# A change to a kernel

A Trainium2 kernel in raw Bass. Each change is traced through the code before it is run; then its result is given, and at the end why.

## The inputs

From the reference program:

~~~python
D_MODEL = 1024
BATCH = 1
SEQ = 512
DEPTH = 2
DEC_BATCH = 8
DEC_SEQ = 4
PAST_LEN = 2048
PAGE_SIZE = 128
N_EVEN = (DEPTH + 1) // 2
N_ODD = DEPTH // 2
CONV_K = 3
EPS = 1e-6
A_WIDTH = D_MODEL // 2
B_HEADS = 8
B_KV_HEADS = 2
B_GROUP = B_HEADS // B_KV_HEADS
B_HEAD_DIM = (D_MODEL // 2) // B_HEADS
WINDOW = 128
AB_SPLITS = [A_WIDTH, 2 * A_WIDTH, 3 * A_WIDTH, 3 * A_WIDTH + B_HEADS * B_HEAD_DIM,
             3 * A_WIDTH + (B_HEADS + B_KV_HEADS) * B_HEAD_DIM]
D_IN_AB = 3 * A_WIDTH + (B_HEADS + 2 * B_KV_HEADS) * B_HEAD_DIM
D_MIX_AB = A_WIDTH + B_HEADS * B_HEAD_DIM
C_HEADS = 8
C_DK = 128
C_DV = D_MODEL // C_HEADS
C_DK_T = C_HEADS * C_DK
C_DV_T = C_HEADS * C_DV
D_IN_C = 2 * C_DK_T + 2 * C_DV_T
HGRN_CHUNK = 64
D_FF = ((8 * D_MODEL // 3 + 255) // 256) * 256
kernel_name = 'hybrid_shortconv_swa_hgrn2_convffn_step'
_drawn_inputs = setup_inputs
def setup_inputs(seed: int = 0) -> dict:
    key = jax.random.key(seed)
    ks = jax.random.split(key, 24)
    f32 = jnp.float32
    def nrm(k, shape, scale=1.0):
        return scale * jax.random.normal(k, shape, f32)
    win_buf = min(WINDOW, PAST_LEN)
    return {
        'x_prompt': nrm(ks[0], (BATCH, SEQ, D_MODEL)),
        'x_sample': nrm(ks[1], (DEC_BATCH, DEC_SEQ, D_MODEL)),
        'state_conv_a': nrm(ks[2], (N_EVEN, DEC_BATCH, CONV_K - 1, A_WIDTH)),
        'cache_swa_k': nrm(ks[3], (N_EVEN, DEC_BATCH, win_buf, B_KV_HEADS, B_HEAD_DIM)),
        'cache_swa_v': nrm(ks[4], (N_EVEN, DEC_BATCH, win_buf, B_KV_HEADS, B_HEAD_DIM)),
        'state_hgrn': nrm(ks[5], (N_ODD, DEC_BATCH, C_HEADS, C_DK, C_DV), 0.3),
        'state_ffn_conv': nrm(ks[6], (DEPTH, DEC_BATCH, CONV_K - 1, D_FF), 0.5),
        'norm_mix_pre': 1.0 + nrm(ks[7], (DEPTH, D_MODEL), 0.02),
        'norm_mix_post': 1.0 + nrm(ks[8], (DEPTH, D_MODEL), 0.02),
        'norm_ffn_pre': 1.0 + nrm(ks[9], (DEPTH, D_MODEL), 0.02),
        'norm_ffn_post': 1.0 + nrm(ks[10], (DEPTH, D_MODEL), 0.02),
        'w_in_ab': nrm(ks[11], (N_EVEN, D_MODEL, D_IN_AB), D_MODEL ** -0.5),
        'conv_a_w': nrm(ks[12], (N_EVEN, CONV_K, A_WIDTH), CONV_K ** -0.5),
        'attn_sinks': nrm(ks[13], (N_EVEN, B_HEADS)),
        'w_out_ab': nrm(ks[14], (N_EVEN, D_MIX_AB, D_MODEL), D_MIX_AB ** -0.5),
        'w_in_c': nrm(ks[15], (N_ODD, D_MODEL, D_IN_C), D_MODEL ** -0.5),
        'hgrn_lb_logits': nrm(ks[16], (DEPTH, C_DK_T)),
        'hgrn_norm_g': 1.0 + nrm(ks[17], (N_ODD, C_DV), 0.02),
        'w_out_c': nrm(ks[18], (N_ODD, C_DV_T, D_MODEL), C_DV_T ** -0.5),
        'w_ffn_up': nrm(ks[19], (DEPTH, D_MODEL, 2 * D_FF), D_MODEL ** -0.5),
        'ffn_conv_w': nrm(ks[20], (DEPTH, CONV_K, D_FF), CONV_K ** -0.5),
        'w_ffn_down': nrm(ks[21], (DEPTH, D_FF, D_MODEL), D_FF ** -0.5),
    }
def setup_inputs(seed=0):
    import zlib
    import numpy as np
    out = dict(_drawn_inputs(seed))
    spreads = {}
    factors = {'norm_ffn_post': 2.914, 'hgrn_norm_g': 5.283}
    for name, (base, spread) in spreads.items():
        noise = np.random.default_rng([zlib.crc32(name.encode()), seed]).standard_normal(out[name].shape)
        drawn = base * np.exp(spread * noise) if base else spread * noise
        out[name] = __import__('jax').numpy.asarray(drawn.astype(out[name].dtype))
    for name, factor in factors.items():
        out[name] = (out[name] * factor).astype(out[name].dtype)
    return out
~~~

## The kernel

This version passes the check below. Parts that the changes do not touch are left out, as marked.

~~~python
from contextlib import ExitStack
import numpy as np
import concourse.bass as bass
from concourse import mybir
F32 = mybir.dt.float32
F32R = mybir.dt.float32r
I32 = mybir.dt.int32
ALU = mybir.AluOpType
ACT = mybir.ActivationFunctionType
AX_X = mybir.AxisListType.X
P = 128
D = 1024
TP, NB, TS = 512, 8, 4
T = TP + NB * TS
H = T // 2
KD = D // P
A_W = 512
CA = A_W // P
WIN = 128
NBLK = TP // WIN
HD = 64
GRP = 4
DFF = 2816
KF = DFF // P
KFH = KF // 2
HEADS = 8
CH = 128
NCH = TP // CH
SPANS = (64, 32, 16, 8)
EPS = 1e-6
F_FLOOR = 2e-9
NEG = -1e30
PHASES = [("in_ab", 18, 8), ("out_ab", 8, 8), ("up0", 2 * KF, 8), ("down0", 2 * KD, KFH),
          ("in_c", 4 * HEADS, 8), ("out_c", 8, 8), ("up1", 2 * KF, 8), ("down1", 2 * KD, KFH)]
UNIT0, TILE0, _n, _t = {}, {}, 0, 0
for _name, _units, _kt in PHASES:
    UNIT0[_name], TILE0[_name] = _n, _t
# ... lines 38 to 44 stand in the diff
V_LB = V_CONVF + 2 * 3 * KF
V_NG = V_LB + 16
V_SINK = V_NG + 1
# ... lines 48 to 50 left out
def gain_col(kind, layer):
    return V_GAIN + (kind * 2 + layer) * KD
def half_of(m):
    n, h = divmod(m, 2)
    kt = [k for name, u, k in PHASES if UNIT0[name] <= n < UNIT0[name] + u][0]
    first = (kt + 1) // 2
    return n, h, (0, first)[h], (first, kt - first)[h]
HALF = (KFH + 1) // 2 * P
class Steps:
    def __init__(self, sem):
        self.sem, self.n = sem, 0
    def mark(self, ins):
        ins.then_inc(self.sem, 1)
        self.n = self.n + 1
    def wait(self, eng):
        eng.wait_ge(self.sem, self.n)
def shape_tables():
# ... lines 68 to 71 left out
    bias = np.where(ok[:, None], -slopes[None, :, None] * dist[:, None], NEG).astype(np.float32)
# ... lines 73 to 91 left out
def build(nc, dram):
    ctx = ExitStack()
    def sb(name, shape, dt=F32, at=ctx):
        return at.enter_context(nc.sbuf_tensor(name, shape, dt))
    def bank(name):
        return ctx.enter_context(nc.psum_tensor(name, [P, 512], F32))
    def sem(name):
        return ctx.enter_context(nc.semaphore(name))
    with ctx:
        x = sb("x", [P, KD, T])
        rstd = sb("rstd", [P, T])
        S = [sb(f"scratch{i}", [P, T]) for i in range(4)]
        vec = sb("vec", [P, NV])
        lb = sb("lb", [P, 8, HEADS])
        eps = sb("eps", [P, 1])
        arrival = sb("arrival", [P, 6])
        ones = sb("ones", [P, P])
        ident = sb("ident", [P, P])
        sp = sb("sp", [P, NB, 2 + TS])
        st_f = sb("st_f", [P, 2, KF, NB, 2])
# ... lines 112 to 129 stand in the diff
                    v_sb = sb("v_sb", [P, T], F32, b)
                    kc = sb("kc", [P, NB, WIN + TS], F32, b)
                    vc = sb("vc", [P, NB, P], F32, b)
# ... lines 133 to 135 left out
                    bias = sb("bias", [P, 8, 2 * WIN], F32, b)
# ... lines 137 to 144 left out
                with ExitStack() as b:
# ... lines 146 to 149 left out
                    AT = sb("AT", [P, TP], F32, b)
# ... lines 151 to 160 left out
                    vbd = sb("vbd", [3 * NB * TS, NB, P], F32R, b)
                    own = sb("own", [3 * NB * TS, NB, P], F32, b)
                    masks = sb("masks", [P, 1 + len(SPANS), CH], I32, b)
# ... lines 164 to 173 stand in the diff
        half_done = sem("half_done")
        cols_done = sem("cols_done")
# ... lines 176 to 181 stand in the diff
        const_a = sem("const_a")
        const_c = sem("const_c")
        state0_in = sem("state0_in")
# ... lines 185 to 189 left out
        h_hi_ready = sem("h_hi_ready")
        h_ready = sem("h_ready")
        x_new = sem("x_new")
# ... lines 193 to 197 left out
        rescaled = sem("rescaled")
# ... lines 199 to 205 left out
        act_step, dve_step, pool_step = sem("act_step"), sem("dve_step"), sem("pool_step")
# ... lines 207 to 212 left out
        names = ("fl_ready", "sig_ready", "ff_ready", "lf_ready", "G_ready", "eG_ready", "qG_ready",
                 "kd_diff", "kd_exp", "kd_ready", "lev_diff", "lev_exp", "lev_ready", "diag_diff", "diag_exp",
                 "diag_ready", "al_done", "al_taken", "u_done", "us_done", "st_ready", "oc_done",
                 "osq_ready", "ostat_done", "ors_ready", "og_ready", "oy_ready", "oy_hi", "oy_lo",
                 "kdT_done", "kdT_hi", "kdT_copied", "v_hi", "v_lo", "vcT_done", "vcT_copied", "vbd_ready", "gn_ready",
                 "sg_ready", "gs_ready", "s0_scaled", "snew_ready", "lb_ready", "lb_done")
# ... lines 219 to 224 stand in the diff
            return ap.rearrange("p (b t) -> p b t", b=NB)
        def later(ap, span):
            return ap.rearrange("p (n a s) -> p n a s", a=2, s=span)[:, :, 1, :]
        R0, R1, R2 = [slice(i * NB * TS, (i + 1) * NB * TS) for i in range(3)]
        def halves_at(t, first):
            return {0: (), 1: (5, 6), 2: ()}.get(t, (t + 4,)) if first else (t + 4,)
        acc_v = [a[:, :, 0:H] for a in acc]
        block = ctx.enter_context(nc.Block())
        @block.sync
        def _(sp_q):
            def unit(name, u, i):
                n, kt_ = UNIT0[name] + u, half_of(2 * UNIT0[name])[3] + half_of(2 * UNIT0[name] + 1)[3]
                if not isinstance(i, int) or n + 4 * i >= 4:
                    sp_q.wait_ge(lo_ready, 2 * (n + 4 * i) - 6)
                src = dram["w_" + name]
# ... lines 240 to 267 left out
        def _(pe):
            def half(m, off, out, moving, kt_base, start, stop, tile_waits=None, ks=None, signal=1):
                n, half_, _, kts = half_of(m + off if isinstance(off, int) else m)
                slot = n % 2
                if ks is None or 0 in ks:
                    pe.wait_ge(lo_ready, m + 1 + off)
                for k in ks or range(kts):
                    cols = slice(half_ * HALF + k * P, half_ * HALF + (k + 1) * P)
                    kk_ = kt_base + k
                    if tile_waits is not None:
                        pe.wait_ge(*tile_waits(kk_))
                    passes = [(w_hi, moving[0]), (w_hi, moving[1]), (w_lo, moving[0])]
                    for q, (w, mv) in enumerate(passes):
                        for t in range(2):
                            mm = pe.matmul(acc[out][:, t, 0:H], w[slot][:, cols], mv[:, kk_, t * H:(t + 1) * H],
# ... lines 283 to 288 stand in the diff
            def last_half(m, moving, kt_base):
                n, half_, _, kts = half_of(m)
                pe.wait_ge(lo_ready, m + 1)
                for t in range(2):
                    for k in range(kts):
                        cols = slice(half_ * HALF + k * P, half_ * HALF + (k + 1) * P)
                        for q, (w, mv) in enumerate([(w_hi, moving[0]), (w_hi, moving[1]), (w_lo, moving[0])]):
                            mm = pe.matmul(acc[1][:, t, 0:H], w[n % 2][:, cols],
                                           mv[:, kt_base + k, t * H:(t + 1) * H],
                                           start=False, stop=k == kts - 1 and q == 2)
                    mm.then_inc((cols_done, half_done)[t], 1)
            def first_pair(name, norm):
                m = 2 * UNIT0[name]
                if TILE0[name]:
                    pe.wait_ge(evac, TILE0[name])
# ... lines 304 to 311 stand in the diff
                    for t in range(2):
                        if src is S[1] and t == 0 and norm % 2:
# ... lines 314 to 320 stand in the diff
            def tile_ready(norm):
                return lambda k: (h_ready, KD * norm + k + 1)
            h = (h_hi, h_lo)
            def values_transposed(part):
                if part == 0:
                    pe.wait_ge(evac, tile("in_ab", 5))
                    for n in range(NBLK):
                        mm = pe.transpose(A[2][:, n * P:(n + 1) * P], v_sb[:, n * P:(n + 1) * P], ident[:])
                else:
                    b0 = 4 * (part - 1)
                    if part == 2:
                        pe.wait_ge(vT_copied, 1)
                    for b in range(4):
                        c = TP + (b0 + b) * TS
                        mm = pe.transpose(A[4 - part][0:TS, b * P:(b + 1) * P], v_sb[:, c:c + TS], ident[:])
                mm.then_inc(vT_done, 1)
            def sample_scores():
# ... lines 338 to 340 left out
                for b in range(NB):
                    r = 32 * (b % 4)
                    mm = pe.matmul(A[b // 4][r:r + 32, 0:WIN + TS], qbd[:, b, :], kc[:, b, :], start=True, stop=True)
                mm.then_inc(s_done, 1)
            def sample_probs_transposed():
                pe.wait_ge(p_ready, 1)
                pe.wait_ge(vT_copied, 3)
                for c in range(2):
                    pe.transpose(A[2][:, c * P:(c + 1) * P], pr_s[:, c, 0:WIN], ident[:])
                    mm = pe.transpose(A[3][0:TS, c * P:(c + 1) * P], pr_s[:, c, WIN:WIN + TS], ident[:])
# ... lines 351 to 359 left out
            def scores(s):
# ... lines 361 to 364 left out
                for j in range(GRP):
                    mm = pe.matmul(A[j // 2][:, (j % 2) * 256 + lo_k:(j % 2) * 256 + 256],
# ... lines 367 to 369 left out
            def probs_transposed(s):
# ... lines 371 to 374 left out
                for c in range(1 if s < 2 else 0, 2):
                    for j in range(GRP):
                        mm = pe.transpose(A[2 + c][:, j * P:(j + 1) * P], pr[s % 2][:, j, c * WIN:(c + 1) * WIN], ident[:])
                mm.then_inc(pT_done, 1)
            def attention_out(s):
                n, g = divmod(s, 2)
                pe.wait_ge(pT_copied, 2 * s + 4)
                first = 1 if n == 0 else 0
                for c in range(first, 2):
                    mm = pe.matmul(A[2][64 * g:64 * g + 64, :], vtok[:, n - 1 + c, 64 * g:64 * g + 64], pT[:, c, :],
                                   start=c == first, stop=c == 1)
                mm.then_inc(o_done, 1)
# ... lines 387 to 395 left out
            first_pair("in_ab", 0)
            pe.wait_ge(const_in, 48)
            for u in range(2, 18):
                pe.wait_ge(evac, u - 1)
                for e in range(2):
                    m = 2 * u + e
# ... lines 402 to 420 stand in the diff
                def up(i, units):
# ... lines 422 to 428 stand in the diff
                    up(i, range(4))
                name = f"down{layer}"
                def down(i, peeled_first):
                    for tile in range(2):
                        pe.wait_ge(evac, TILE0[name] + tile - 1 + 2 * i)
                        for r in range(2):
# ... lines 435 to 445 stand in the diff
                down(KD // 2 - 1, False)
                stats(norm + 1)
            ffn(0)
            def levels(hd, which):
                b = (1, 2, 3, 0, 1)[which]
                lhs, rhs = (E2, E1) if which == 0 else (lev[which - 1], lev[which - 1])
                for c in range(NCH):
                    cs = slice(c * CH, (c + 1) * CH)
                    out, moving = A[b][:, cs], rhs[:, cs]
                    if which:
                        out = A[b][:, c * (CH // 2):(c + 1) * (CH // 2)]
                        moving = later(moving, SPANS[which - 1])
                    mm = pe.matmul(out, lhs[:, cs], moving, start=True, stop=True)
                mm.then_inc(C["al_done"], 1)
            def hgrn_tick(t, prev, cur):
# ... lines 461 to 501 left out
                if cur is not None:
# ... lines 503 to 510 left out
                        pe.wait_ge(evac, tile("in_c", 2) + 4 * cur)
# ... lines 512 to 515 left out
                    if t == 7:
# ... lines 517 to 519 left out
                        for c in range(NCH):
                            mm = pe.matmul(A[2][:, c * P:(c + 1) * P], kt[:, c, :], vt[:, c, :], start=True, stop=True)
                        mm.then_inc(C["u_done"], 1)
            def head(hd, prev, units):
                for u in units:
                    pe.wait_ge(evac, TILE0["in_c"] + u - 1 + 4 * hd)
# ... lines 526 to 532 left out
            def yc_ready(k):
                return (C["oy_lo"], k + 1)
            m = 2 * UNIT0["out_c"]
            for u in range(2):
                pe.wait_ge(evac, TILE0["out_c"] + u - 1)
# ... lines 538 to 549 stand in the diff
            step = Steps(act_step)
            def split(m, off):
                s = m + off if isinstance(off, int) else m
                if s >= 2 * UNITS:
                    return
                n, h_, kt0, kts = half_of(s)
                if h_ == 0:
                    act.wait_ge(raw_ready[n % 4], 16 * ((m // 2) // 4 + 1) + (off * 2))
                if not isinstance(off, int) or s >= 4:
                    act.wait_ge(half_done, m - 3 + off)
                cols = slice(kt0 * P, (kt0 + kts) * P)
                act.copy(w_hi[n % 2][:, h_ * HALF:h_ * HALF + kts * P], raw[n % 4][:, cols]).then_inc(hi_ready, 1)
            def buffer_free(norm, k):
                if not isinstance(k, int) or (KD - 1) * norm + k >= 2:
                    act.wait_ge(sq_added, (KD - 1) * norm - 1 + k)
            def norm_root(norm, out):
# ... lines 566 to 574 stand in the diff
                    act.activation(h_hi[:, k, :], x[:, k, :], ACT.Copy, scale=vec[:, k + col:k + col + 1]
                                   ).then_inc(h_hi_ready, 1)
                    if name == "in_ab" and k < 2:
                        split(2 * k, 0)
                        split(2 * k + 1, 0)
                    if k == (7 if name == "in_ab" else 6):
                        split(2 * UNIT0[name] + 4, 0)
# ... lines 582 to 587 left out
            normed(0, gain_col(MIX_PRE, 0), "in_ab", lambda k: act.wait_ge(x_in[k], 16))
# ... lines 589 to 642 left out
            for m in range(1, 36):
# ... lines 644 to 651 left out
                    act.wait_ge(evac, tile("in_ab", 7 + 3 * c))
# ... lines 653 to 655 left out
                    act.wait_ge(evac, tile("in_ab", 8 + 3 * c))
# ... lines 657 to 659 left out
                if m == 13:
                    act.wait_ge(evac, tile("in_ab", 4))
# ... lines 662 to 671 left out
            def out_tile(count, norm, k, e):
                buffer_free(norm, k)
                act.wait_ge(evac, count)
                act.activation(S[e][:], mix[:, k, :], ACT.Square).then_inc(sq_ready, 1)
            def last_out(norm):
                k = KD - 1
                buffer_free(norm, k)
                act.wait_ge(mix_cols, (norm + 1) // 2)
                act.activation(S[1][:, 0:H], mix[:, k, 0:H], ACT.Square).then_inc(sq_cols, 1)
                act.wait_ge(evac, TILE0[("out_ab", "down0", "out_c", "down1")[norm // 2]] + KD)
                act.activation(S[1][:, H:T], mix[:, k, H:T], ACT.Square).then_inc(sq_ready, 1)
            def out_phase(name, norm):
                for k in range(KD):
# ... lines 685 to 690 stand in the diff
            def boundary(post, pre_kind=None, layer=None, name=None):
                norm_root(post, S[3])
                if post == 3:
# ... lines 694 to 699 left out
                normed(pre, gain_col(pre_kind, layer), name, lambda k: act.wait_ge(x_new, KD * (pre - 1) + 1 + k))
            out_phase("out_ab", 1)
            boundary(1, FFN_PRE, 0, "up0")
            act.wait_ge(stored, 5 * 16)
            def ffn(layer):
                name = f"up{layer}"
                def up(i, s_off, first=False):
                    for u in range(2):
                        pair = CA + KF * layer + u + 2 * i
# ... lines 709 to 721 stand in the diff
                            if t == 2:
# ... lines 723 to 732 stand in the diff
                with act.Fori(1, KF // 2 - 1) as i:
                    up(i, 0)
                up(KF // 2 - 1, 8 * (KF // 2 - 1))
                name = f"down{layer}"
                def down(i, s_off):
                    for e in range(2):
                        last = e == 1 and s_off > 0
# ... lines 740 to 745 stand in the diff
                with act.Fori(0, KD // 2 - 1) as i:
                    down(i, 0)
                act.preload_act_table_set("natural_log_exp_and_others")
                down(KD // 2 - 1, 8 * (KD // 2 - 1))
                if layer == 0:
                    boundary(3, MIX_PRE, 1, "in_c")
# ... lines 752 to 757 left out
            def hgrn_tick(t, prev, cur):
                if prev is not None:
                    if t == 0:
# ... lines 761 to 765 left out
                        act.activation(sg[:], sg[:], ACT.Exp, scale=-1.0).then_inc(C["sg_ready"], 1)
# ... lines 767 to 773 left out
                    if t == 4:
                        act.wait_ge(C["ostat_done"], prev + 1)
                        for z in range(2):
                            step.mark(act.activation(S[3][:, z * H:(z + 1) * H], A[z][:, 0:H], ACT.Ln, bias=eps[:],
                                                       scale=1.0 / P))
# ... lines 779 to 847 left out
        def _(dve):
            step = Steps(dve_step)
            def split(m, off):
# ... lines 851 to 853 left out
                n, h_, kt0, kts = half_of(s)
                dve.wait_ge(hi_ready, m + 1 + off)
                cols, to = slice(kt0 * P, (kt0 + kts) * P), slice(h_ * HALF, h_ * HALF + kts * P)
                dve.tensor_tensor(w_lo[n % 2][:, to], raw[n % 4][:, cols], w_hi[n % 2][:, to], ALU.subtract
                                  ).then_inc(lo_ready, 1)
# ... lines 859 to 864 left out
            def conv(src, w0, w1, count, sample_count):
                dve.wait_ge(tap_ready, count + 1)
# ... lines 867 to 872 left out
                dve.scalar_tensor_tensor(y[:, 2:TP], src[:, 0:TP - 2], w0, y[:, 2:TP], ALU.mult, ALU.add)
                dve.scalar_tensor_tensor(ys, sp[:, :, 0:TS], w0, ys, ALU.mult, ALU.add).then_inc(conv_done, 1)
            dve.wait_ge(vec_in, 16)
            for k in range(KD):
                h_lo_tile(0, k, gain_col(MIX_PRE, 0))
                if k < 2:
# ... lines 879 to 889 stand in the diff
            def lower_bounds_a():
                l0, l1 = [vec[:, V_LB + HEADS * i:V_LB + HEADS * (i + 1)] for i in range(2)]
                step.mark(dve.tensor_tensor(lb[:, 0, :], l0, l1, ALU.max))
# ... lines 893 to 969 left out
            for m in range(3, 36):
                u = m // 2
                if m % 2 and m > 3:
                    dve.wait_ge(half_done, m + 1)
                    src, r2 = acc_v[u % 2], tok2(rstd[:])
                    c, r = divmod(u - 6, 3)
                    if u < 4:
                        dve.scalar_tensor_tensor(tok2(q_sb[:, u, :]), src, HD ** -0.5, r2, ALU.mult, ALU.mult
                                                 ).then_inc(evac, 1)
                    elif u < 6:
                        dve.tensor_tensor(tok2((k_sb, v_sb)[u - 4][:]), src, r2, ALU.mult).then_inc(evac, 1)
                    elif r == 0:
                        if c:
                            dve.wait_ge(g_ready, c)
                        dve.tensor_tensor(tok2(S[0][:]), src, r2, ALU.mult).then_inc(evac, 1)
                    elif r == 1:
                        dve.wait_ge(gate_ready, 2 * c + 1)
                        dve.tensor_tensor(tok2(S[3][:]), src, tok2(S[0][:]), ALU.mult).then_inc(evac, 1)
                    else:
                        dve.wait_ge(gate_ready, 2 * c + 2)
                        dve.tensor_tensor(tok2(S[0][:]), src, tok2(S[1][:]), ALU.mult).then_inc(evac, 1)
# ... lines 991 to 994 left out
                for f in extra.get(m, []):
                    f()
                if m >= 12 and (m - 12) % 6 == 5:
# ... lines 998 to 1006 stand in the diff
                    dve.tensor_copy(mix[:, KD - 1, t * H:(t + 1) * H], acc[1][:, t, 0:H]).then_inc(out, 1)
            def out_phase(name, post):
# ... lines 1009 to 1015 stand in the diff
            def boundary(post, layer, pre_kind=None, pre_layer=None, name=None):
                dve.wait_ge(rstd_ready, 2 * (post + 1))
                pre = (post + 1) // 2
                pg = gain_col(MIX_POST if post % 4 == 1 else FFN_POST, layer)
# ... lines 1020 to 1037 left out
            def ffn(layer):
                name = f"up{layer}"
                def first_unit(t):
                    pair = CA + KF * layer
                    if t == 1:
                        dve.wait_ge(sp_ready, pair)
                        dve.wait_ge(sq_added, (KD - 1) * (3 + 4 * layer))
                        first_pair(name, (S[0][:], S[3][:]))
                        dve.wait_ge(rstd_ready, 2 * (3 + 4 * layer))
                        dve.tensor_tensor(S[0][:], S[0][:], rstd[:], ALU.mult).then_inc(rescaled, 1)
                        dve.wait_ge(rescaled, RESCALED[name] + 1)
                    else:
                        split(2 * UNIT0[name] + 7, 0)
                        dve.wait_ge(gate_ready, pair + CA + 1)
                        dve.tensor_tensor(S[3][:], S[3][:], S[2][:], ALU.mult).then_inc(rescaled, 1)
                        dve.wait_ge(g_hi_ready, pair + 1)
                        dve.tensor_tensor(g_lo[:, 0, :], S[3][:], g_hi[:, 0, :], ALU.subtract).then_inc(g_ready, 1)
                def up(i, s_off, first=False):
                    for u in range(2):
                        j = u + 2 * i
                        pair = CA + KF * layer + j
                        w = V_CONVF + layer * 3 * KF
                        for t in range(4):
                            if first and u == 0 and t in (1, 3):
                                first_unit(t)
                                continue
# ... lines 1064 to 1078 stand in the diff
                base = step.n
                up(0, 0, True)
                per = step.n - base
                base = step.n
                with dve.Fori(1, KF // 2 - 1) as i:
                    step.n = base + per * (i - 1)
                    up(i, 0)
                step.n = base + per * (KF // 2 - 2)
                up(KF // 2 - 1, 8 * (KF // 2 - 1))
                name = f"down{layer}"
                def down(i, s_off):
                    for e in range(2):
                        for t in range(4):
# ... lines 1092 to 1098 stand in the diff
                down(KD // 2 - 1, 8 * (KD // 2 - 1))
                if layer == 0:
                    boundary(3, 0, MIX_PRE, 1, "in_c")
# ... lines 1102 to 1113 left out
            def states(prev, cur):
                dve.wait_ge(C["u_done"], cur + 1)
# ... lines 1116 to 1170 left out
                    dve.wait_ge(evac, tile("in_c", 0) + 4 * cur)
# ... lines 1172 to 1176 left out
                    dve.wait_ge(evac, tile("in_c", 3) + 4 * cur)
# ... lines 1178 to 1286 left out
        def _(pool):
# ... lines 1288 to 1331 left out
            pool.wait_ge(evac, tile("in_ab", 3))
# ... lines 1333 to 1340 left out
            pool.wait_ge(evac, tile("in_ab", 4))
# ... lines 1342 to 1356 left out
            for m in range(12, 36):
                c, r = divmod(m - 12, 6)
                if r == 1:
                    pool.wait_ge(evac, tile("in_ab", 6 + 3 * c))
                    pool.tensor_tensor(S[0][:], S[0][:], rstd[:], ALU.mult).then_inc(gate_ready, 1)
                if r == 3:
                    conv_side(S[3], lambda: st_a[:, c, :, :], lambda: tail_a[:, c, :], c, tile("in_ab", 7 + 3 * c))
                if r == 4:
                    pool.wait_ge(conv_done, c + 1)
                    pool.tensor_tensor(S[1][:], S[1][:], rstd[:], ALU.mult).then_inc(gate_ready, 1)
# ... lines 1367 to 1370 left out
            def ffn(layer):
                base = step.n
                def gate(j, ready, count):
                    pair = CA + KF * layer + j
                    conv_side(S[0], lambda: st_f[:, layer, j, :, :], lambda: tail_f[:, layer, j, :], pair, count, ready)
                    pool.wait_ge(act_done, KF * layer + j + 1)
                    pool.tensor_tensor(S[2][:], S[2][:], rstd[:], ALU.mult).then_inc(gate_ready, 1)
# ... lines 1378 to 1384 stand in the diff
                    step.wait(pool)
                    for out, state in (("o_ca", tail_a), ("o_cs", st_a), ("o_fp", tail_f), ("o_fs", st_f)):
                        pool.dma_start(dram[out], state[:]).then_inc(conv_states_out, 16)
                pool.wait_ge(evac, tile(f"up{layer}", 2 * KF - 1))
                add_squares(3 + 4 * layer)
                add_squares(4 + 4 * layer, post=True)
            ffn(0)
            def hgrn(prev, cur):
# ... lines 1393 to 1398 left out
                if cur is not None:
                    for l in range(3):
                        key_level(l, cur)
                        if l == 0:
# ... lines 1403 to 1405 left out
                            if prev is None:
                                pool.wait_ge(rescaled, RESCALED["in_c"] + 2)
                            pool.wait_ge(evac, tile("in_c", 1) + 4 * cur)
# ... lines 1409 to 1436 left out
def _layouts(a):
    f = {k: np.asarray(v) for k, v in a.items()}
    xt = np.concatenate([f["x_prompt"][0], f["x_sample"].reshape(NB * TS, D)], 0).T
    def units(w, cols, kt=8):
# ... lines 1441 to 1446 left out
    pair = [np.concatenate([j * HD + h0, (GRP + j) * HD + h0]) for j in range(GRP)]
# ... lines 1448 to 1460 left out
    def cols(v):
# ... lines 1462 to 1475 left out
_OUTS = {"o_x": (P, KD, T), "o_kp": (P, WIN), "o_ks": (P, NB, WIN), "o_vp": (WIN, P), "o_vs": (NB, WIN, P),
         "o_ca": (P, CA, 2), "o_cs": (P, CA, NB, 2), "o_fp": (P, 2, KF, 2), "o_fs": (P, 2, KF, NB, 2),
         "o_sp": (HEADS, P, P), "o_ss": (HEADS, P, NB, P)}
# ... lines 1479 to 1485 stand in the diff
        arrays["in_" + name] = a
        dram[name] = nc.dram_tensor("in_" + name, a.shape, mybir.dt.from_np(a.dtype), kind="ExternalInput").ap()
    for name, shape in _OUTS.items():
        dram[name] = nc.dram_tensor(name, shape, F32, kind="ExternalOutput").ap()
# ... lines 1490 to 1502 left out
~~~

## The check

Each version is built for the chip and then run in the instruction-level simulator with its race detector on. The run must end, and the outputs must be finite and agree with the reference within bounds. A version can fail by a data race, a semaphore race, a deadlock, NaN or inf, wrong values, a read of memory that it has not written, or a refusal by the build. The simulator fills memory that was never written with NaN and refuses most reads of bytes that still belong to an earlier tile.

## Change 1, to the kernel above

~~~diff
--- before.py
+++ after.py
@@ -38,7 +38,10 @@
     _n += _units
     _t += _units if _kt == 8 else _units // 2
 UNITS = _n
-RESCALED = {"in_ab": 0, "up0": 2, "in_c": 4, "up1": 6}
+WIDE = (("out_ab", KD - 1), ("up0", 2 * KF), ("down0", KD - 1), ("out_c", KD - 1), ("up1", 2 * KF), ("down1", KD - 1))
+CROSS0 = {name: sum(c for _, c in WIDE[:i]) for i, (name, _) in enumerate(WIDE)}
+W0, W1 = 364, 360
+RESCALED = {"in_ab": 0, "up0": 2, "in_c": 2 + 2 * KF, "up1": 4 + 2 * KF}
 V_GAIN = 0
 V_CONVA = V_GAIN + 64
 V_CONVF = V_CONVA + 3 * CA
@@ -112,18 +115,19 @@
         tail_f = sb("tail_f", [P, 2, KF, 2])
         st_a = sb("st_a", [P, CA, NB, 2])
         tail_a = sb("tail_a", [P, CA, 2])
+        cross = [sb(f"cross{i}", [P, T]) for i in range(2)]
         raw = [sb(f"raw{i}", [P, KFH * P]) for i in range(4)]
         w_hi = [sb(f"w_hi{i}", [P, KFH * P], F32R) for i in range(2)]
         w_lo = [sb(f"w_lo{i}", [P, KFH * P], F32R) for i in range(2)]
         with ExitStack() as at:
-            h_hi = sb("h_hi", [P, KD, T], F32R, at)
-            h_lo = sb("h_lo", [P, KD, T], F32R, at)
+            h_pair = sb("h_pair", [P, KD, 2, T], F32R, at)
+            h_hi, h_lo = h_pair[:, :, 0, :], h_pair[:, :, 1, :]
         with ExitStack() as at:
             mix = sb("mix", [P, KD, T], F32, at)
             over = sb("mix_rest", [P, KD, T], F32, at)
             with ExitStack() as a:
-                y_hi = sb("y_hi", [P, KD, T], F32R, a)
-                y_lo = sb("y_lo", [P, KD, T], F32R, a)
+                y_pair = sb("y_pair", [P, KD, 2, T], F32R, a)
+                y_hi, y_lo = y_pair[:, :, 0, :], y_pair[:, :, 1, :]
                 with ExitStack() as b:
                     q_sb = sb("q_sb", [P, GRP, T], F32, b)
                     k_sb = sb("k_sb", [P, T], F32, b)
@@ -164,10 +168,11 @@
                     mask_s = sb("mask_s", [NB * TS, NB * TS], I32, b)
                     keep = sb("keep", [P, T], F32, b)
             with ExitStack() as a:
-                g_hi = sb("g_hi", [P, KF, T], F32R, a)
-                g_lo = sb("g_lo", [P, KF, T], F32R, a)
+                g_pair = sb("g_pair", [P, KF, 2, T], F32R, a)
+                g_hi, g_lo = g_pair[:, :, 0, :], g_pair[:, :, 1, :]
         acc = [ctx.enter_context(nc.psum_tensor(f"acc{i}", [P, 2, 512], F32)) for i in range(2)]
         A = [bank(f"aux{i}") for i in range(4)]
+        wide = [(acc[i][:, 0, :], acc[i][:, 1, :], A[i]) for i in range(2)]
         raw_ready = [sem(f"raw_ready{i}") for i in range(4)]
         hi_ready = sem("hi_ready")
         lo_ready = sem("lo_ready")
@@ -176,6 +181,7 @@
         mix_cols = sem("mix_cols")
         sq_cols = sem("sq_cols")
         evac = sem("evac")
+        cross_ready = sem("cross_ready")
         x_in = [sem(f"x_in{k}") for k in range(KD)]
         vec_in = sem("vec_in")
         const_in = sem("const_in")
@@ -219,6 +225,8 @@
         C = {n: sem(n) for n in names}
         def tile(name, i):
             return TILE0[name] + i + 1
+        def crossed(name, i):
+            return CROSS0[name] + i + 1
         def tok2(ap):
             return ap.rearrange("p (a b) -> p a b", a=2)
         def sample(ap, n=TS):
@@ -283,6 +291,27 @@
                                            start=start and k == 0 and q == 0, stop=stop and k == kts - 1 and q == 2)
                 if signal:
                     mm.then_inc(half_done, signal)
+            def wide_half(m, off, out, pair, kt_base, start, stop, tile_waits=None, ks=None, signal=1):
+                n, half_, _, kts = half_of(m + off if isinstance(off, int) else m)
+                slot = n % 2
+                b0, b1, b2 = wide[out]
+                if ks is None or 0 in ks:
+                    pe.wait_ge(lo_ready, m + 1 + off)
+                for k in ks or range(kts):
+                    cols = slice(half_ * HALF + k * P, half_ * HALF + (k + 1) * P)
+                    kk_ = kt_base + k
+                    if tile_waits is not None:
+                        pe.wait_ge(*tile_waits(kk_))
+                    both = pair[:, kk_, :, :].rearrange("p a t -> p (a t)")
+                    first, last = start and k == 0, stop and k == kts - 1
+                    for i, (b, c) in enumerate(((b0, W0), (b1, W0), (b2, W1))):
+                        pe.matmul(b[:, 0:c], w_hi[slot][:, cols], both[:, i * W0:i * W0 + c], start=first,
+                                  stop=last and i == 1, skip_group_check=True)
+                    for t, b in enumerate((b0[:, 0:H], b2[:, W1 - H:W1])):
+                        mm = pe.matmul(b, w_lo[slot][:, cols], both[:, t * H:(t + 1) * H], start=False, stop=last,
+                                       skip_group_check=True)
+                if signal:
+                    mm.then_inc(half_done, signal)
             def keep_warm(n):
                 for _ in range(n):
                     pe.matmul(A[3][:, 0:P], ones[:], ones[:], start=True, stop=True)
@@ -304,8 +333,12 @@
                 for k in range(8):
                     e = k // 4
                     for u in range(2):
-                        half(m + 2 * u + e, 0, u, h, 4 * e, e == 0, e == 1, tile_ready(norm // 2) if u == 0 else None,
-                             ks=[k % 4], signal={(0, 3): 1, (0, 7): 1, (1, 7): 2}.get((u, k), 0))
+                        rest = dict(tile_waits=tile_ready(norm // 2) if u == 0 else None, ks=[k % 4],
+                                    signal={(0, 3): 1, (0, 7): 1, (1, 7): 2}.get((u, k), 0))
+                        if name in CROSS0:
+                            wide_half(m + 2 * u + e, 0, u, h_pair, 4 * e, e == 0, e == 1, **rest)
+                        else:
+                            half(m + 2 * u + e, 0, u, h, 4 * e, e == 0, e == 1, **rest)
                 stats(norm)
             def stats(norm):
                 for src, ready, count in ((S[2], sq_added, KD - 1), (S[1], sq_ready, KD)):
@@ -314,7 +347,7 @@
                             pe.wait_ge(sq_cols, (norm + 1) // 2)
                         else:
                             pe.wait_ge(ready, count * (norm + 1))
-                        mm = pe.matmul(A[t][:, 0:H], ones[:], src[:, t * H:(t + 1) * H], start=src is S[2],
+                        mm = pe.matmul(A[2 + t][:, 0:H], ones[:], src[:, t * H:(t + 1) * H], start=src is S[2],
                                        stop=src is S[1])
                         if src is S[1]:
                             mm.then_inc(stat_done, 1)
@@ -402,19 +435,21 @@
                     half(m, 0, u % 2, h, 4 * e, e == 0, e == 1)
                     for f in extra.get(m, []):
                         f()
-            def out_phase(name, moving, norm, ready, first=0):
+            def out_phase(name, norm, ready, first=0):
                 for tile in range(first, KD):
                     pe.wait_ge(evac, TILE0[name] + tile - 1)
                     for e in range(2):
                         m = 2 * (UNIT0[name] + tile) + e
                         if tile == KD - 1 and e == 1:
-                            last_half(m, moving, 4)
-                            continue
-                        half(m, 0, tile % 2, moving, 4 * e, e == 0, e == 1, ready if tile == 0 else None)
+                            last_half(m, (y_hi, y_lo), 4)
+                        elif tile == KD - 1:
+                            half(m, 0, tile % 2, (y_hi, y_lo), 0, True, False)
+                        else:
+                            wide_half(m, 0, tile % 2, y_pair, 4 * e, e == 0, e == 1, ready if tile == 0 else None)
                 stats(norm)
             def yb_ready(k):
                 return (yb_lo, 9) if k < GRP else (g_ready, k - GRP + 1)
-            out_phase("out_ab", (y_hi, y_lo), 1, yb_ready)
+            out_phase("out_ab", 1, yb_ready)
             def ffn(layer):
                 name = f"up{layer}"
                 norm = 2 + 4 * layer
@@ -422,7 +457,7 @@
                     for u in units:
                         pe.wait_ge(evac, TILE0[name] + u - 1 + 4 * i)
                         for e in range(2):
-                            half(2 * (UNIT0[name] + u) + e, 8 * i, u % 2, h, 4 * e, e == 0, e == 1)
+                            wide_half(2 * (UNIT0[name] + u) + e, 8 * i, u % 2, h_pair, 4 * e, e == 0, e == 1)
                 first_pair(name, norm)
                 up(0, (2, 3))
                 with pe.Fori(1, KF // 2) as i:
@@ -435,11 +470,15 @@
                             if peeled_first and tile == 0:
                                 pe.wait_ge(g_ready, CA + KF * layer + (KFH, KF)[r])
                             for e in range(2):
-                                if isinstance(i, int) and i == KD // 2 - 1 and (tile, r, e) == (1, 1, 1):
-                                    last_half(2 * (UNIT0[name] + 3) + 1 + 8 * i, (g_hi, g_lo), KFH + 6)
-                                    continue
-                                half(2 * (UNIT0[name] + 2 * tile + r) + e, 8 * i, tile, (g_hi, g_lo),
-                                     KFH * r + 6 * e, r == 0 and e == 0, r == 1 and e == 1)
+                                m, off = 2 * (UNIT0[name] + 2 * tile + r) + e, 8 * i
+                                where = (KFH * r + 6 * e, r == 0 and e == 0, r == 1 and e == 1)
+                                if isinstance(i, int) and i == KD // 2 - 1 and tile == 1:
+                                    if (r, e) == (1, 1):
+                                        last_half(m + off, (g_hi, g_lo), KFH + 6)
+                                    else:
+                                        half(m, off, tile, (g_hi, g_lo), *where)
+                                else:
+                                    wide_half(m, off, tile, g_pair, *where)
                 down(0, True)
                 with pe.Fori(1, KD // 2 - 1) as i:
                     down(i, False)
@@ -538,12 +577,12 @@
                 for e in range(2):
                     for t in ((0,), (1, 2), (3,), (4,))[2 * u + e]:
                         hgrn_tick(t, HEADS - 1, None)
-                    half(m + 2 * u + e, 0, u, (y_hi, y_lo), 4 * e, e == 0, False, yc_ready if u == 0 else None,
+                    wide_half(m + 2 * u + e, 0, u, y_pair, 4 * e, e == 0, False, yc_ready if u == 0 else None,
                          ks=range(4 - e), signal=int(m + 2 * u + e == m))
             for u in range(2):
-                half(m + 2 * u + 1, 0, u, (y_hi, y_lo), 4, False, True, yc_ready if u == 0 else None,
-                     ks=[3], signal=1 + u)
-            out_phase("out_c", (y_hi, y_lo), 5, None, first=2)
+                wide_half(m + 2 * u + 1, 0, u, y_pair, 4, False, True, yc_ready if u == 0 else None,
+                          ks=[3], signal=1 + u)
+            out_phase("out_c", 5, None, first=2)
             ffn(1)
         @block.scalar
         def _(act):
@@ -566,9 +605,13 @@
                 for t in range(2):
                     cols = slice(t * H, (t + 1) * H)
                     act.wait_ge(stat_done, 2 * norm + t + 1)
-                    step.mark(act.activation(out[:, cols], A[t][:, 0:H], ACT.Ln, bias=eps[:], scale=1.0 / D))
+                    step.mark(act.activation(out[:, cols], A[2 + t][:, 0:H], ACT.Ln, bias=eps[:], scale=1.0 / D))
                     step.wait(act)
                     act.activation(out[:, cols], out[:, cols], ACT.Exp, scale=-0.5).then_inc(rstd_ready, 1)
+            def cross_out(done, i):
+                act.wait_ge(half_done, done)
+                act.copy(cross[i][:, 0:T - W1], wide[i][1][:, T - W0:W0])
+                act.copy(cross[i][:, T - W1:T], wide[i][2][:, 0:W1]).then_inc(cross_ready, 1)
             def normed(pre, col, name, arrived):
                 for k in range(KD):
                     arrived(k)
@@ -685,6 +728,8 @@
                     split(2 * (UNIT0[name] + k) + 4, 0)
                     if k == KD - 1:
                         last_out(norm)
+                    else:
+                        cross_out(2 * (UNIT0[name] + k) + 2, k % 2)
                     split(2 * (UNIT0[name] + k) + 5, 0)
                     if k < KD - 1:
                         out_tile(tile(name, k), norm, k, k % 2)
@@ -709,13 +754,14 @@
                         for t in range(4):
                             for q in halves_at(t, first and u == 0):
                                 split(2 * UNIT0[name] + 4 * u + q + s_off, 8 * i if s_off == 0 else 0)
-                            if t == 1 and u == 0 and first:
+                            if first and u == 0 and t == 1:
+                                for z in range(2):
+                                    cross_out(2 * (UNIT0[name] + z) + 2, z)
                                 norm_root(2 + 4 * layer, rstd)
+                            elif t % 2 and not (first and u == 0):
+                                cross_out(2 * UNIT0[name] + 4 * u + t + 1 + 8 * i, t // 2)
                             if t == 1:
-                                if first and u == 0:
-                                    act.wait_ge(rescaled, RESCALED[name] + 1)
-                                else:
-                                    act.wait_ge(evac, tile(name, 2 * u) + 4 * i)
+                                act.wait_ge(rescaled, RESCALED[name] + 2 * u + 1 + 4 * i)
                                 w = V_CONVF + (layer * 3 + 2) * KF
                                 act.activation(S[1][:], S[0][:], ACT.Copy, scale=vec[:, bass.ds(w + u + 2 * i, 1)]
                                                ).then_inc(tap_ready, 1)
@@ -723,10 +769,7 @@
                                 act.wait_ge(conv_done, pair + 1)
                                 act.activation(S[2][:], S[1][:], ACT.Gelu_apprx_tanh).then_inc(act_done, 1)
                             if t == 3:
-                                if first and u == 0:
-                                    act.wait_ge(rescaled, RESCALED[name] + 2)
-                                else:
-                                    act.wait_ge(evac, tile(name, 2 * u + 1) + 4 * i)
+                                act.wait_ge(rescaled, RESCALED[name] + 2 * u + 2 + 4 * i)
                                 act.copy(g_hi[:, u + 2 * i, :], S[3][:]).then_inc(g_hi_ready, 1)
                 up(0, 0, True)
                 act.preload_act_table_set("gelu_apprx_tanh_and_others")
@@ -740,6 +783,8 @@
                         for t in range(4):
                             if last and t == 3:
                                 last_out(3 + 4 * layer)
+                            elif t == 3:
+                                cross_out(2 * UNIT0[name] + 4 * e + 4 + 8 * i, e)
                             split(2 * UNIT0[name] + 4 * e + t + 4 + s_off, 8 * i if s_off == 0 else 0)
                         if not last:
                             out_tile(tile(name, e) + 2 * i, 3 + 4 * layer, 2 * i + e, e)
@@ -879,11 +924,19 @@
                     split(2 * k, 0)
                     split(2 * k + 1, 0)
             split(4, 0)
+            def wide_out(out, i, count):
+                dve.wait_ge(cross_ready, count)
+                dve.tensor_tensor(out[:, 0:W0], wide[i][0][:, 0:W0], cross[i][:, 0:W0], ALU.add)
+                return dve.tensor_tensor(out[:, W0:T], wide[i][1][:, 0:T - W0], cross[i][:, W0:T], ALU.add
+                                         ).then_inc(evac, 1)
             def first_pair(name, outs):
                 m = 2 * UNIT0[name]
                 for u, out in enumerate(outs):
-                    dve.wait_ge(half_done, m + 2 * u + 2)
-                    dve.tensor_copy(tok2(out), acc_v[u]).then_inc(evac, 1)
+                    if name in CROSS0:
+                        wide_out(out, u, crossed(name, u))
+                    else:
+                        dve.wait_ge(half_done, m + 2 * u + 2)
+                        dve.tensor_copy(tok2(out), acc_v[u]).then_inc(evac, 1)
                 for q in halves_at(1, True):
                     split(m + q, 0)
                 dve.wait_ge(evac, TILE0[name] + 2)
@@ -998,9 +1051,8 @@
                     c = (m - 12) // 6
                     dve.wait_ge(g_hi_ready, c + 1)
                     dve.tensor_tensor(y_lo[:, GRP + c, :], S[0][:], y_hi[:, GRP + c, :], ALU.subtract).then_inc(g_ready, 1)
-            def out_tile(u_done, out, k):
-                dve.wait_ge(half_done, u_done)
-                dve.tensor_copy(tok2(mix[:, k, :]), acc_v[out]).then_inc(evac, 1)
+            def out_tile(count, out, k):
+                wide_out(mix[:, k, :], out, count)
             def last_out(u_done, post):
                 for t, (done, count, out) in enumerate(((cols_done, post, mix_cols), (half_done, u_done, evac))):
                     dve.wait_ge(done, count)
@@ -1009,7 +1061,7 @@
                 for k in range(KD):
                     split(2 * (UNIT0[name] + k) + 4, 0)
                     if k < KD - 1:
-                        out_tile(2 * (UNIT0[name] + k) + 2, k % 2, k)
+                        out_tile(crossed(name, k), k % 2, k)
                     else:
                         last_out(2 * (UNIT0[name] + k) + 2, post)
                     split(2 * (UNIT0[name] + k) + 5, 0)
@@ -1064,15 +1116,19 @@
                             for q in halves_at(t, first and u == 0):
                                 split(2 * UNIT0[name] + 4 * u + q + s_off, 8 * i if s_off == 0 else 0)
                             if t == 1:
-                                dve.wait_ge(half_done, 2 * UNIT0[name] + 4 * u + 2 + 8 * i)
                                 dve.wait_ge(sp_ready, pair)
-                                dve.tensor_tensor(tok2(S[0][:]), acc_v[0], tok2(rstd[:]), ALU.mult).then_inc(evac, 1)
+                                wide_out(S[0], 0, crossed(name, 2 * u) + 4 * i)
+                                dve.wait_ge(evac, tile(name, 2 * u) + 4 * i)
+                                dve.tensor_tensor(S[0][:], S[0][:], rstd[:], ALU.mult).then_inc(rescaled, 1)
                             if t == 2:
+                                dve.wait_ge(rescaled, RESCALED[name] + 2 * u + 1 + 4 * i)
                                 conv(S[0], col(w, j), col(w + KF, j), pair, pair)
                             if t == 3:
-                                dve.wait_ge(half_done, 2 * UNIT0[name] + 4 * u + 4 + 8 * i)
+                                wide_out(S[3], 1, crossed(name, 2 * u + 1) + 4 * i)
                                 dve.wait_ge(gate_ready, pair + CA + 1)
-                                dve.tensor_tensor(tok2(S[3][:]), acc_v[1], tok2(S[2][:]), ALU.mult).then_inc(evac, 1)
+                                dve.wait_ge(evac, tile(name, 2 * u + 1) + 4 * i)
+                                dve.tensor_tensor(S[3][:], S[3][:], S[2][:], ALU.mult).then_inc(rescaled, 1)
+                                dve.wait_ge(rescaled, RESCALED[name] + 2 * u + 2 + 4 * i)
                                 dve.wait_ge(g_hi_ready, pair + 1)
                                 dve.tensor_tensor(g_lo[:, j, :], S[3][:], g_hi[:, j, :], ALU.subtract
                                                   ).then_inc(g_ready, 1)
@@ -1092,7 +1148,7 @@
                             if t == 3 and e == 1 and s_off > 0:
                                 last_out(2 * UNIT0[name] + 8 + s_off, 2 + 2 * layer)
                             elif t == 3:
-                                out_tile(2 * UNIT0[name] + 4 * e + 4 + 8 * i, e, 2 * i + e)
+                                out_tile(crossed(name, e) + 2 * i, e, 2 * i + e)
                             split(2 * UNIT0[name] + 4 * e + t + 4 + s_off, 8 * i if s_off == 0 else 0)
                 with dve.Fori(0, KD // 2 - 1) as i:
                     down(i, 0)
@@ -1378,7 +1434,7 @@
                 gate(0, rescaled, RESCALED[f"up{layer}"] + 1)
                 with pool.Fori(1, KF) as j:
                     step.n = base + 3 * j
-                    gate(j, evac, tile(f"up{layer}", 0) + 2 * j)
+                    gate(j, rescaled, RESCALED[f"up{layer}"] + 1 + 2 * j)
                 step.n = base + 3 * KF
                 if layer == 1:
                     pool.wait_ge(sp_ready, CA + 2 * KF)
@@ -1479,7 +1535,7 @@
 def kernel(**inputs):
     import concourse.bacc as bacc
     from concourse.bass_utils import run_bass_kernel_spmd
-    nc = bacc.Bacc("TRN2", target_bir_lowering=False, num_devices=1)
+    nc = bacc.Bacc("TRN2", target_bir_lowering=False, num_devices=1, dynamic_dma_scratch_size=2048)
     arrays, dram = {}, {}
     for name, a in {**_layouts(inputs), **shape_tables()}.items():
         a = np.ascontiguousarray(a)
~~~

### Trace

1. The diff in order.
 - `WIDE`, `CROSS0`, `W0, W1 = 364, 360` and new `RESCALED` bases.
 - `cross` holds two [P,544] tiles. `h_pair`, `y_pair` and `g_pair` interleave hi and lo per k.
 - `wide[i]` is `acc[i]` banks 0 and 1 plus `A[i]`. New semaphore `cross_ready`.
 - `wide_half` on PE. `first_pair`, `out_phase`, `up` and `down` use it outside in_ab/in_c and the last tile. `stats` moves to `A[2 + t]`.
 - out_c's first pair uses `wide_half` around `hgrn_tick`.
 - ACT: `norm_root` reads `A[2 + t]`, `cross_out` is added, and up waits become `rescaled`.
 - DVE: `wide_out` and separate scaling. Pool waits on `rescaled`. DMA scratch becomes 2048.

2. Column arithmetic. Is 2T covered? 364+364+360 = 1088. Bank b0 holds hi tokens 0..363. Bank b1 holds hi tokens 364..543 in columns 0..179, then lo tokens 0..183 in 180..363. Bank b2 holds lo tokens 184..543. `cross` takes `[180:364]` into 0..183 and b2 into 184..543. The two DVE adds cover 0..363 and 364..543. The `w_lo` products go to b0 columns 0..271 and b2 columns 88..359, and b2 column 88 is token 272. All sums are placed correctly, each piece stays under 512 fp32, and each bank gets its own `start` before the `w_lo` passes.

3. Counts. out_ab makes 7 crossings, up0 2+2+40 = 44, and down0 6+1 = 7, which match `WIDE`. In up, ACT waits `2*UNIT0+4u+t+1+8i`: +2, +4, +6, +8, the ends of tiles 0..3. In down it waits `4e+4+8i`, two units per tile. `rescaled` goes 2 (in_ab), 44 (up0), 2 (in_c), so in_c starts at 46 = 2+2*KF and up1 at 48. These agree.

4. Reuse of `cross[i]` and `wide[i]`. Can ACT overwrite `cross[0]` for tile 2 while DVE reads tile 0? ACT waits `half_done` of tile 2, and PE entered that tile after `evac` counted tile 0, which DVE raises on its second add. DVE reads PSUM only after `cross_ready`, so ACT has left those banks. Closed by the `evac` wait.

5. Statistics in A[2] and A[3]. In out_ab, PE has waited `(yb_lo, 9)` before the stats, after attention used those banks. In in_ab, `values_transposed(0)` waits `tile("in_ab", 5)`; DVE's scaled evacuations consume `rstd`, produced after ACT's Ln reads. This move closes.

6. Space and aliasing. h and mix live in two consecutive `with ExitStack() as at`, so the second starts where the first was released. h takes 8*2*2176 = 34816 bytes, and `mix` plus `mix_rest` also take 34816. Were they not overlaid, x 17408, rstd 2176, S 8704, raw 22528, w_hi and w_lo 22528, h 34816, mix pair 34816 and g 95744 would give 238720 bytes per partition, above the 224 KiB (229376) in the Trainium skill's SBUF page. So the overlay is real and the name `mix_rest` fits it.

7. Which bytes does each h tile now share? Before, `h_hi[:, k, :]` lay at offset 2176*k, exactly on `mix[:, k, :]`, and `h_lo` lay wholly on `mix_rest`. Now `h_pair[:, k, 0, :]` lies at 4352*k. k=0 hi is on mix[0] and k=0 lo on mix[1]. k=1 hi is on mix[2] and lo on mix[3]. k=3 hi is on mix[6] and lo on mix[7]. k=4 and above are on `mix_rest`.

8. Follow a boundary, post=1, pre=1. ACT `normed` waits `x_new` at `KD * (pre - 1) + 1 + k`. For k=1 it waits for 2, then writes `h_hi[:, 1, :]`, the bytes of mix[2]. The DVE body that folds mix into x is left out, but the wait counts one `x_new` per k, and x[2] is announced only by the third. Under the old layout the waits covered this: the write for k hit mix[k], already consumed. Under the new one the write for k=1 comes after the second announcement, while mix[2] belongs to the third. Nothing printed makes ACT wait for a read of mix[2]. Could DVE read all of mix ahead of its first `x_new`? The printed waits do not show that.

9. Does a later wait catch it? `h_hi_ready` and `h_ready` order h_lo and PE after the write, not the write after mix's readers. `evac` orders only the producers of mix. The suspicion stands at boundary 1 and recurs at 3 and 5.

10. out_c's first pair. `wide_half` with u=0 writes A[0] and with u=1 A[1], interleaved with `hgrn_tick(t, HEADS - 1, None)`. ACT's unchanged tick 4 reads `A[z][:, 0:H]` for z 0 and 1 as head 7's statistics, after `ostat_done`. PE waits for head 7's result, `oy_lo` 8, only at the final `ks=[3]`, after it has opened both groups. If PE's hidden statistics matmul comes between the halves, it lands on an open group's columns. If it comes before them, the wide writes have no wait for ACT's read. The `lo_ready` waits concern weights only. Here too two uses of one PSUM bank are unordered, or the sum is destroyed.

11. Remaining places. `cross` has 4352 bytes, while scratch drops from 16 KiB to 2 KiB. `wide_out` has one PSUM input and one SBUF input per add, legal under the skill's PSUM page. `y_pair` and `g_pair` overlay one another as their predecessors did, and g is written after out_ab's matmuls ended. ACT's tap and Pool's tail reads of S[0] follow `rescaled`.

12. Weighing. Columns, counts and the double buffers hold. The interleaving of h breaks its tile-for-tile overlay on mix, so ACT's write of h tile 1 and DVE's read of mix tile 2 are unordered at the first boundary. The clash on A[0] and A[1] in out_c comes later. Wrong values could follow from either, but the race detector should report the unordered access first. The forecast is a data race.

Verdict before the run: it fails with a data race (chance of passing: 6 in 100).

### Result

The version failed with a data race.

~~~text
RaceCondition: Single-core race (core 0)
WRITE(h_pair) without proper synchronization with prior op WRITE(mix) which is DVE instruction #209, but this WRITE is only synchronized with DVE instructions through #208.
Prior Instruction I-7317 : DVE TensorTensor out=[dt.float32@mix_set+1088:[[4352, 128], [1, 544]]] in=[dt.float32@mix_set+1088:[[4352, 128], [1, 544]], dt.float32@scratch3_set:[[544, 128], [1, 544]]] op=AluOpType.mult  update:S[dve_step]++1
Current Instruction I-5722 : ACT Activation wait:S[x_new]>=2 out=[dt.float32r@h_pair_set+1088:[[8704, 128], [1, 544]]] in=[dt.float32@x_set+544:[[4352, 128], [1, 544]], 0, dt.float32@vec_set+33:[[234, 128], [1, 1]], 0] func=ActivationFunctionType.Copy  update:S[h_hi_ready]++1
~~~

## Trying a fix

Step 8 found it: ACT's h_pair+1088 write, after x_new>=2, hits mix tile 2, whose multiply is DVE #209; the wait covers #208. Putting mix_rest first cures every boundary. Step 10's A[0]/A[1] clash in out_c needs ticks first, then an oy_lo wait.

~~~diff
--- before.py
+++ after.py
@@ -124,6 +124,6 @@
             h_hi, h_lo = h_pair[:, :, 0, :], h_pair[:, :, 1, :]
         with ExitStack() as at:
+            over = sb("mix_rest", [P, KD, T], F32, at)
             mix = sb("mix", [P, KD, T], F32, at)
-            over = sb("mix_rest", [P, KD, T], F32, at)
             with ExitStack() as a:
                 y_pair = sb("y_pair", [P, KD, 2, T], F32R, a)
@@ -575,7 +575,9 @@
             for u in range(2):
                 pe.wait_ge(evac, TILE0["out_c"] + u - 1)
+                for t in ((0, 1, 2), (3, 4))[u]:
+                    hgrn_tick(t, HEADS - 1, None)
+            pe.wait_ge(C["oy_lo"], HEADS)
+            for u in range(2):
                 for e in range(2):
-                    for t in ((0,), (1, 2), (3,), (4,))[2 * u + e]:
-                        hgrn_tick(t, HEADS - 1, None)
                     wide_half(m + 2 * u + e, 0, u, y_pair, 4 * e, e == 0, False, yc_ready if u == 0 else None,
                          ks=range(4 - e), signal=int(m + 2 * u + e == m))
~~~

With mix in slots 8 to 15, h tiles 0 to 3 touch only mix_rest; tile k from 4 touches mix 2k-8 and 2k-7, at most k, already announced by x_new. Space is unchanged. In out_c no wide group opens before head 7 is finished. The risks are a left-out reader of A[0] or A[1] that oy_lo does not follow, or a left-out wait that needs the earlier half_done. Both look less likely than a pass. Chance of passing: 70 in 100.

The patched version passed the check.

The run confirms the patched version as a whole; it was not run on a chip. Swapping `over` and `mix` cures the reported fault at every boundary. The `out_c` hunk was not tested alone, so its need is unproven: the try states step 10's clash as fact, but it rests on left-out `hgrn_tick` lines. That hunk gives up the overlap of the first pair's halves with the later ticks, and makes the `yc_ready` waits there redundant. The printed lines show no other place to mend.

## Why change 1 failed

Two engines' accesses to the same bytes, at least one of them a write, must be ordered by waits, directly or through other instructions. The message applies that rule, and the Trainium skill's architecture page calls unsynced concurrent access to the same memory a real hazard, since engines run independently. Before the change the separate `h_hi` put tile k exactly on mix[k], so the wait for k + 1 announcements was enough. A chip could lose part of h or of mix, depending on timing (not run).

The trace in hindsight. The forecast was right, and steps 7 and 8 decided it. What step 8 could not see in the left-out DVE body, the message supplies.

Step 5 rests on left-out lines for the later norms, and it does not mention that `keep_warm` writes A[3], where the second half of the statistics now goes.

Step 10 states a second fault as certain, but the failing run did not show it and it leans on hidden `hgrn_tick` lines. The patched version rules out the clash with the ticks by running them, and waiting for `oy_lo` 8, before the first wide group; its pass does not show whether the old order would have failed. Step 9's recurrence at boundaries 3 and 5 is likely, not run.

To carry over. When a buffer that overlays another through consecutive allocation scopes has its tiles interleaved or reordered, recompute which old tile each new tile covers. Then check that the waits order each new tile's write after the last access to every old tile that it covers.
